# A change to a kernel

A Trainium2 kernel in raw Bass. Each change is traced through the code before it is run; then its result is given, and at the end why.

## The inputs

From the reference program:

~~~python
D_MODEL = 1024
BATCH = 1
SEQ = 512
DEPTH = 1
SSD_EXPAND = 2
D_SSD = SSD_EXPAND * D_MODEL
SSD_HEADDIM = 64
SSD_HEADS = D_SSD // SSD_HEADDIM
SSD_GROUPS = 8
SSD_STATE = 128
SSD_CONV = 4
SSD_CHUNK = 128
D_XBC = D_SSD + 2 * SSD_GROUPS * SSD_STATE
POOL_WINDOWS = (2, 4, 8, 16)
POOL_GROUPS = len(POOL_WINDOWS)
D_POOL = D_MODEL
POOL_GDIM = D_POOL // POOL_GROUPS
N_BRANCHES = 2
SPLIT_OFFSETS = (D_SSD, D_SSD + D_XBC, D_SSD + D_XBC + SSD_HEADS, D_SSD + D_XBC + SSD_HEADS + D_POOL)
D_IN_PROJ = D_SSD + D_XBC + SSD_HEADS + D_POOL + N_BRANCHES * D_MODEL
N_EXPERTS = 64
TOP_K = 8
N_EXPERT_GROUPS = 8
EXPERTS_PER_GROUP = N_EXPERTS // N_EXPERT_GROUPS
TOPK_GROUPS = 4
D_EXPERT = 256
D_SHARED = 256
ROUTED_SCALE = 2.5
MOE_BLOCK = 128
N_ADA = 6
EPS = 1e-6
DEPTH_2 = 2
N_A = DEPTH_2 // 2
N_B = DEPTH_2 - N_A
PLE_DIM = 256
RWKV_HEAD = 64
RWKV_HEADS = D_MODEL // RWKV_HEAD
DECAY_LORA = 64
ICLR_LORA = 64
GN_EPS = 64e-5
DIFF_HEAD = 64
ROPE_DIMS = DIFF_HEAD // 4
def setup_inputs(seed=0):
    out = dict(first_inputs(seed))
    for name, value in second_inputs(seed + 1).items():
        if name != "x":
            out[name + "_2"] = value
    return out
def setup_inputs(seed=0):
    import zlib
    import numpy as np
    out = dict(_drawn_inputs(seed))
    spreads = {}
    factors = {'D_skip': 3.647,
     'ssd_norm_g': 2.738,
     'pool_scale': 2.736,
     'norm_post_2': 3.162,
     'a_lnx_g_2': 3.975,
     'a_lnx_b_2': 2.958,
     'kv_norm_2': 3.965,
     'b_subln_2': 7.096,
     'ple_norm_2': 3.332}
    for name, (base, spread) in spreads.items():
        noise = np.random.default_rng([zlib.crc32(name.encode()), seed]).standard_normal(out[name].shape)
        drawn = base * np.exp(spread * noise) if base else spread * noise
        out[name] = jnp.asarray(drawn.astype(out[name].dtype))
    for name, factor in factors.items():
        out[name] = (out[name] * factor).astype(out[name].dtype)
    return out
~~~

## The kernel

This version passes the check below. Parts that the changes do not touch are left out, as marked.

~~~python
import numpy as np
import concourse.bass as bass
from concourse import mybir
F32 = mybir.dt.float32
I32 = mybir.dt.int32
ALU = mybir.AluOpType
ACT = mybir.ActivationFunctionType
AX = mybir.AxisListType
ds = bass.ds
P, T, D, KD, NT = 128, 512, 1024, 8, 4
HEAD = 64
E_ALL, F_E = 64, 256
# ... lines 13 to 17 left out
class Signal:
    def __init__(self, nc, book, name, by=1, first=0):
        self.sem, self.book, self.name, self.by, self.n = nc.alloc_semaphore(name), book, name, by, 0
        self.known = book.setdefault(name, {})
        self.named = {}
    def tick(self, *key):
        self.n += self.by
        if key:
            assert key not in self.named, (self.name, key)
            self.named[key] = self.n
        return self.sem, self.by
    def at(self, *key):
        if key not in self.named and key not in self.known:
            self.book.setdefault("unknown", set()).add((self.name, key))
        return self.sem, self.named.get(key, self.known.get(key, 1))
    def now(self):
        return self.sem, self.n
    def all(self):
        return self.sem, self.known.get("all", 1)
# ... lines 37 to 40 left out
class Steps:
    def __init__(self, K, name):
        make = lambda e: K.new_signal(f"{name}_{e}", 1)
        self.pe, self.act, self.dve, self.pool = make("products"), make("activations"), make("vectors"), make("pool")
# ... lines 45 to 47 left out
    def at(self, key, i):
        return self.sem, self.first + self.named.get((key,), self.known.get((key,), self.by)) + i * self.known.get("all", self.by)
    def now(self, i):
        return self.sem, self.first + self.n + i * self.known.get("all", self.by)
class TurnSteps:
    def __init__(self, K):
        self.pe, self.act, self.dve = K.new_turns("turn_products", 1), K.new_turns("turn_activations", 1), K.new_turns("turn_vectors", 1)
# ... lines 55 to 117 left out
class Weights:
    N = 6
    def __init__(self, K):
        self.K, self.next = K, 0
        self.slots = [K.sb(f"weights{n}", [P, 2048]) for n in range(self.N)]
        self.arrived = [K.new_signal(f"weights{n}_arrived") for n in range(self.N)]
        self.last = K.book.setdefault("weights_last", {})
    def take(self, n):
        self.next += n
        return self.next - n
    def tile(self, i, rows, cols):
        return self.slots[i % self.N][:, 0:rows * cols].rearrange("p (k n) -> p k n", n=cols)
    def tick(self, i):
        return self.arrived[i % self.N].tick(i)
    def here(self, i):
        return self.arrived[i % self.N].at(i)
    def left(self, i, signal, also=None):
        self.last[i] = signal.name
        inc = signal.tick("w", i)
        if also is not None:
            self.last[also], signal.named["w", also] = signal.name, signal.n
        return inc
# ... lines 140 to 142 left out
class Kernel:
    def __init__(self, nc, book):
        self.nc, self.book, self.signals = nc, book, []
        self.psum = nc.alloc_psum_tensor("psum_all", [P, 8, 512], F32)
        self.held = [None] * 8
        self.W = Weights(self)
        self.consts = self.sb("const_cols", [P, CONST_SMALL])
        self.vec = self.sb("vector_cols", [P, VEC_COLS])
        self.h = self.sb("h", [P, KD, T])
        self.u = self.sb("u", [P, KD, T])
        self.sq_both = self.sb("sq", [P, 2 * T])
        self.sq = [self.sq_both[:, n * T:n * T + T] for n in range(2)]
        self.rstd = self.sb("rstd", [P, T])
        self.mod = self.sb("mod", [P, 48])
        self.c_act = self.sb("c_act", [P, KD])
        self.ada = [self.sb(f"ada_sums{n}", [P, 256]) for n in range(2)]
        self.stat = self.sb("stat", [P, 64])
        self.eps, self.logs, self.log_at = self.stat[:, 24:28], self.stat[:, 40:60], 0
        self.join_w2, self.join_gain = self.stat[:, 8:16], self.stat[:, 28:36]
        self.BIG = 28160
        self.big = self.sb("big", [P, self.BIG])
        self.big_at = 0
    def sb(self, name, shape, dt=F32):
        return self.nc.alloc_sbuf_tensor(name, shape, dt)
    def new_signal(self, name, by=16):
        s = Signal(self.nc, self.book, name, by)
        self.signals.append(s)
        return s
# ... lines 171 to 177 left out
    def carve(self, *shape):
        n = int(np.prod(shape))
        a = self.big[:, self.big_at:self.big_at + n]
        self.big_at += n
        assert self.big_at <= self.BIG, self.big_at
        if len(shape) == 2:
            return a.rearrange("p (a b) -> p a b", b=shape[1])
        if len(shape) == 3:
            return a.rearrange("p (a b c) -> p a b c", b=shape[1], c=shape[2])
        return a
# ... lines 188 to 193 left out
    def bank(self, b, signal, *key):
        if self.held[b] is not None:
            s, k = self.held[b]
            self.nc.tensor.wait_ge(*s.at(*k))
        self.held[b] = signal, key
        return self.psum[:, b, :]
def load(K, i, view):
    if i >= K.W.N:
        K.nc.sync.wait_ge(*K.W.gone(i))
    K.nc.sync.dma_start(K.W.slots[i % K.W.N][:, 0:view.shape[-1]], view).then_inc(*K.W.tick(i))
def two_tiles(K, i, rows, n):
    return K.W.slots[i % K.W.N][:, 0:2 * rows * n].rearrange("p (a k n) -> p a k n", a=2, k=rows)
def products(pe, out, terms):
    for n, (lhsT, rhs) in enumerate(terms):
        last = pe.matmul(out, lhsT, rhs, start=n == 0, stop=n == len(terms) - 1)
    return last
def column_terms(w, j, src, rows=KD):
    return [(w[:, k, j * P:(j + 1) * P], src[:, k, :]) for k in range(rows)]
# ... lines 212 to 215 left out
def tile(a, t):
    return a[:, t * P:(t + 1) * P]
# ... lines 218 to 276 left out
    K.eps_here = q.dve.at("eps")
    act_rstd(K, q, "mix")
def dve_ada(K, q, s, i, after=None):
# ... lines 280 to 299 left out
        at = 32 * (k % 4)
# ... lines 301 to 361 left out
class Ssd:
    def __init__(self, K):
        self.y = K.carve(16, T)
        self.headq, self.cdb = K.carve(4, NT, 32), K.carve(NT, 32)
        self.Dsk = K.carve(32)
        self.pre = [K.carve(T + 3) for _ in range(2)]
        self.post = [K.carve(4, T) for _ in range(2)]
        self.zs = [K.carve(NT, 256) for _ in range(2)]
        self.xs_tok, self.xdt, self.xdec = K.carve(NT, 256), K.carve(NT, 256), K.carve(NT, 256)
        self.B_tok, self.CB, self.prev = K.carve(NT, P), K.carve(NT, P), K.carve(NT, 256)
        self.ss, self.nss = K.carve(NT), K.carve(NT)
        at = K.big_at
        self.W, self.cs_all = K.carve(4, NT, P), K.carve(4, T)
        self.ytok, self.t1 = K.carve(NT, 256), K.carve(NT, 256)
        self.rows = K.big[0:32, at:at + 12 * T].rearrange("p (a b) -> p a b", b=T)
        self.scan = self.CB.rearrange("p a b -> p (a b)")
# ... lines 378 to 418 left out
    A = K.stat[0:32, 18:19]
# ... lines 420 to 473 left out
def ssd_sp(K, A, X, q, qd, w0):
    sp = K.nc.sync
    def weights(g):
# ... lines 477 to 609 left out
        act.activation(X.nss, X.ss, ACT.Ln, scale=1.0 / 256, bias=K.eps[:, 0:1]).then_inc(*q.act.tick())
        act.wait_ge(*q.act.now())
        act.activation(X.nss, X.nss, ACT.Exp, scale=-0.5).then_inc(*q.act.tick("rstd", b))
# ... lines 613 to 705 left out
class Rows:
    def __init__(self, src, extra):
        n = src.shape[1] // 2
        self.a11, self.a21, self.a12, self.a22 = src[:, 0:n, 0:HALF], src[:, 0:n, HALF:T], src[:, n:2 * n, 0:HALF], src[:, n:2 * n, HALF:T]
        self.s1, self.s2, self.s4 = extra
        self.s3 = self.a21
class Columns:
    def __init__(self, b1, b2, extra):
        n = b1.shape[1] // 2
        self.b11, self.b21, self.b12, self.b22 = b1[:, 0:n, :], b1[:, n:2 * n, :], b2[:, 0:n, :], b2[:, n:2 * n, :]
        self.t1, self.t2, self.t4 = (e.rearrange("p (k m) -> p k m", m=P) for e in extra)
        self.t3 = self.b12
# ... lines 718 to 721 left out
class Seven:
    def __init__(self, K, banks):
        self.banks = a, b, c = banks
        self.r1 = K.psum[:, a, 0:HALF]
        self.r4, self.r6 = K.psum[:, b, 0:HALF], K.psum[:, b, HALF:T]
        self.r7, self.r5 = K.psum[:, c, 0:HALF], K.psum[:, c, HALF:T]
def rows_dve(K, q, key, R, src_read=None):
# ... lines 729 to 750 left out
def seven_pe(K, q, n, R, key, B, Z, r1_read, between=None):
# ... lines 752 to 800 left out
class Pooling:
    WINDOWS, PAD = (2, 4, 8, 16), 16
    def __init__(self, K):
        self.mixed, self.work = K.carve(KD, T), K.carve(12 * T)
        at = self.spare_at = K.big_at
        self.inv = [K.carve(T) for _ in range(4)]
        self.xp = [[K.carve(self.PAD + T) for _ in range(2)] for _ in range(2)]
        self.sums = [K.carve(self.PAD + T) for _ in range(2)]
        self.pooled = [K.carve(2, T) for _ in range(4)]
        K.big_at = at
# ... lines 811 to 841 left out
        at = CONST_COLS[f"inv{win}"][0]
# ... lines 843 to 884 left out
class Combine:
    OUTER, LOADS = 4, 36
    def __init__(self, K, Y, X, w0):
        self.K, self.w0 = K, w0
        K.big_at = X.spare_at
        even, odd = K.carve(4 * T), K.carve(6 * T)
        self.merged = K.carve(KD, T)
        self.gate = [[X.work[:, (8 + 2 * j + i) * T:(9 + 2 * j + i) * T] for i in range(2)] for j in range(2)]
        self.wide = [[even[:, 0:2 * T], even[:, 2 * T:4 * T], K.sq_both[:, :]], in_three(odd)]
        self.narrow = [in_three(a[:, 0:3 * T]) for a in (even, odd)]
        self.y_rows = Rows(Y, in_three(X.work, HALF))
        self.u_rows = Rows(K.u, (Y[:, 0:4, 0:HALF], Y[:, 4:8, 0:HALF], Y[:, 8:12, HALF:T]))
        self.mixed_rows = Rows(X.mixed, in_three(X.work[:, 0:6 * T], HALF))
        self.p1, self.p5 = K.rstd[:, 0:HALF], K.rstd[:, HALF:T]
        self.pool_c21, self.pool_c22, self.pool_c12 = (K.sq_both[:, i * HALF:(i + 1) * HALF] for i in range(3))
        self.sets = [Seven(K, (0, 1, 2)), Seven(K, (3, 4, 5))]
# ... lines 901 to 908 left out
        K, loads = self.K, self.loads_of(n)
# ... lines 910 to 931 left out
def combine_ssd_pe(K, C, q, a):
    pe, (first, second) = K.nc.tensor, C.loads_of(a)
    pe.wait_ge(*K.W.here(first))
    pe.wait_ge(*K.W.here(second))
    seven_pe(K, q, a, C.y_rows, "y", C.unit(a), C.sets[a % 2], (q.act, "c11", a)).then_inc(*K.W.left(second, q.pe, first))
def combine_unit_pe(K, C, q, n):
    pe, (i,) = K.nc.tensor, C.loads_of(n)
    pe.wait_ge(*K.W.here(i))
# ... lines 940 to 943 left out
    seven_pe(K, q, n, rows, key, C.unit(n), C.sets[n % 2], r1_read).then_inc(*K.W.left(i, q.pe))
def combine_pe(K, C, q, before):
# ... lines 946 to 949 left out
    pe.wait_ge(*before.act.all())
# ... lines 951 to 961 left out
def combine_act(K, C, q):
    act = K.nc.scalar
    for a in range(C.OUTER):
# ... lines 965 to 967 left out
        act.activation(C.merged[:, 2 * a, 0:HALF], Z.r1, ACT.Copy).then_inc(*q.act.tick("c11", a))
# ... lines 969 to 972 left out
        gate = C.gate[j % 2]
# ... lines 974 to 987 left out
def combine_columns_dve(K, C, q, n):
    dve = K.nc.vector
    for i in C.loads_of(n):
        dve.wait_ge(*K.W.here(i))
# ... lines 992 to 994 left out
def combine_early_dve(K, C, q, before):
    dve = K.nc.vector
    combine_columns_dve(K, C, q, 0)
    dve.wait_ge(*before.act.all())
    rows_dve(K, q, "y", C.y_rows)
def combine_ssd_dve(K, C, q, j):
    dve, gate = K.nc.vector, C.gate[j % 2][0]
# ... lines 1002 to 1005 left out
    gate = C.gate[j % 2]
# ... lines 1007 to 1011 left out
        gate = C.gate[j % 2]
# ... lines 1013 to 1020 left out
def combine_dve(K, C, q, before):
# ... lines 1022 to 1034 left out
    for jj in range(4):
# ... lines 1036 to 1046 left out
            combine_columns_dve(K, C, q, n + 3)
        combine_ssd_dve(K, C, q, 2 * jj + 1)
        if jj == 3:
# ... lines 1050 to 1059 stand in the diff
        if j % 2 == 0:
            pe.wait_ge(*K.W.here(w))
        K.bank(j % 4, q.dve, "h", j)
        for k, (lhsT, rhs) in enumerate(column_terms(K.W.tile(w, KD, 256), j % 2, X.merged)):
            if j == 0:
# ... lines 1065 to 1073 stand in the diff
        dve.wait_ge(*(q.pe.at("out", j) if j % 2 == 0 else q.pe.at("w", w0 + j // 2)))
        dve.scalar_tensor_tensor(K.h[:, j, :], K.psum[:, j % 4, :], K.mod[:, 16 + j:17 + j], K.h[:, j, :],
# ... lines 1076 to 1083 stand in the diff
        act.wait_ge(*q.dve.at("h", j))
        act_square_added(K, q, "ffn", j, K.h[:, j, :])
    act_rstd(K, q, "ffn")
# ... lines 1087 to 1108 left out
ORDER = list(dict.fromkeys(parts_in_order()))
LOAD_OF = {part: i for i, part in enumerate(ORDER)}
LAST_OTHER = max((b, len(parts) - 1) for b, parts in enumerate(BLOCKS) if len(parts) > 1)
LAST_USE = {r: b for b, parts in enumerate(BLOCKS) for r, _, _, _ in parts}
class Moe:
    TURN, AHEAD, RING, LEAD = 12, 8, 12, 6
    def __init__(self, K):
# ... lines 1116 to 1130 left out
        self.x_rows = [K.carve(D) for _ in range(NT)] + self.shared_y
        self.xT = [K.carve(KD, P) for _ in range(2)]
        self.chosenT, self.scoreT = (self.xT[n].rearrange("p a b -> p (a b)")[0:E_ALL, 0:T] for n in range(2))
        self.act, self.hid = [K.carve(F_E) for _ in range(2)], [K.carve(F_E) for _ in range(2)]
        self.hidT = [K.carve(2, P) for _ in range(2)]
        last = K.carve(D)
# ... lines 1137 to 1142 stand in the diff
def part_here(K, r, n):
    i = LOAD_OF[r, n]
    return K.expert_in[i % Moe.RING].at(i)
# ... lines 1146 to 1152 stand in the diff
        load(K, w0 + 1 + n, A["t_shared"][0:P, n * 2048:(n + 1) * 2048])
# ... lines 1154 to 1160 stand in the diff
        elif i >= 6:
            sp.wait_ge(*K.W.gone(next(j for j in range(w0 + 4, w0 + 10) if j % K.W.N == i - 6)))
        e = sp.value_load(K.number[0:1, 2 + r:3 + r], min_val=0, max_val=E_ALL - 1)
        sp.dma_start(X.ring[i % X.RING], A["t_experts"][ds(e * P, P), n * 2048:(n + 1) * 2048]) \
            .then_inc(*K.expert_in[i % X.RING].tick(i))
# ... lines 1166 to 1172 left out
def router_pe(K, X, q, qu, w):
    pe, wt = K.nc.tensor, K.W.tile(w, KD, E_ALL)
    pe.wait_ge(*K.W.here(w))
# ... lines 1176 to 1179 left out
    ins.then_inc(*K.W.left(w, q.pe))
# ... lines 1181 to 1185 left out
def router_act(K, A, X, q, before, w):
    act = K.nc.scalar
    for s in (before.pe, before.act, before.dve):
        act.wait_ge(*s.all())
    act.dma_start(X.bias, A["router_bias"][0].partition_broadcast(P)).then_inc(*K.bias_in.tick("all_in"))
    act.wait_ge(*q.pe.at("w", w))
    act.activation(K.sq[0], K.psum[:, 5, :], ACT.Copy).then_inc(*q.act.tick("score halves"))
# ... lines 1193 to 1200 left out
def router_dve(K, X, q, before):
# ... lines 1202 to 1204 left out
    for s in (before.pe, before.act, before.dve):
        dve.wait_ge(*s.all())
# ... lines 1207 to 1212 left out
    dve.wait_ge(*K.bias_in.at("all_in"))
# ... lines 1214 to 1221 left out
    this = X.gs.unsqueeze(3).to_broadcast([P, NT, G, G])
# ... lines 1223 to 1272 left out
def count_act(K, X, q):
    act = K.nc.scalar
    for name, dst, b in (("chosenT", X.chosenT, 5), ("scoreT", X.scoreT, 4)):
        act.wait_ge(*q.pe.at(name))
        act.activation(dst, K.psum[0:E_ALL, b, :], ACT.Copy).then_inc(*q.act.tick(name))
# ... lines 1278 to 1425 left out
    pe, xT, bank = K.nc.tensor, X.xT[b % 2], b % 2
# ... lines 1427 to 1505 left out
    pool.indirect_dma_start(K.total_rows, bass.IndirectOffsetOnAxis(ap=rows[:, n:n + 1], axis=0), y, None,
                            bounds_check=T - 1, oob_is_err=False, compute_op=ALU.add).then_inc(*K.added.tick(e))
    for i in range(1, len(parts)):
        pool.wait_ge(*(K.added_other.now() if K.added_other.n else K.cleared.at("all_in")))
        pool.indirect_dma_start(K.other_rows, bass.IndirectOffsetOnAxis(ap=rows[:, 2 + i:3 + i], axis=0), y, None,
                                bounds_check=T - 1, oob_is_err=False, compute_op=ALU.add) \
# ... lines 1512 to 1616 left out
def moe_pool(K, X, q, before):
    pool = K.nc.gpsimd
    for s in (before.pe, before.act, before.dve):
        pool.wait_ge(*s.all())
    pool.memset(X.y[0], 0.0).then_inc(*q.pool.tick("zero"))
    pool.wait_ge(*q.pool.at("zero"))
    pool.dma_start(K.other_rows.rearrange("(t p) d -> p t d", p=P), X.y[0].unsqueeze(1).to_broadcast([P, NT, D])) \
        .then_inc(*K.cleared.tick("all_in"))
# ... lines 1625 to 1681 left out
def extra_pe(K, X, q, i):
# ... lines 1683 to 1685 left out
    products(pe, K.psum[:, 7, 0:3], [(X.sel[0][:, t, :], X.rhs[0][:, t, 0:3]) for t in range(NT)]).then_inc(*q.pe.tick("list"))
# ... lines 1687 to 1705 left out
def extra_act(K, X, q, i):
# ... lines 1707 to 1714 left out
    act.activation(X.y[0][:, 0:512], K.psum[:, 2, :], ACT.Copy).then_inc(*q.act.tick("y"))
# ... lines 1716 to 1719 left out
    pool.indirect_dma_start(X.x_rows[0], None, K.u_rows, bass.IndirectOffsetOnAxis(ap=rows[:, 0:1], axis=0)) \
# ... lines 1721 to 1725 left out
    pool.indirect_dma_start(K.total_rows, bass.IndirectOffsetOnAxis(ap=rows[:, 1:2], axis=0), X.y[0], None,
                            compute_op=ALU.add).then_inc(*K.turn_added.tick("added"))
def extra_sp(K, A, X, q, i):
    sp = K.nc.sync
    sp.wait_ge(*q.dve.at("expert", i))
    sp.sem_inc(K.waits_alone, 1)
    e = sp.value_load(K.number[0:1, 1:2], min_val=0, max_val=E_ALL - 1)
    for n in range(3):
        sp.dma_start(K.W.slots[n][:, :], A["t_experts"][ds(e * P, P), n * 2048:(n + 1) * 2048]) \
            .then_inc(*K.turn_weights[n].tick("w"))
def extra_blocks(K, A, X, q, qm, w_last):
    nc = K.nc
    lanes = (nc.tensor, nc.scalar, nc.vector, nc.gpsimd, nc.sync)
    for lane in lanes:
        lane.wait_ge(*qm.dve.all())
    nc.vector.wait_ge(*qm.pe.all())
    nc.vector.wait_ge(*qm.act.all())
    limit = nc.values_load(K.number[0:1, 0:1], min_val=0, max_val=EXTRA)
    with nc.Fori(0, EXTRA, SEVEN) as first:
        with nc.If(first < limit):
            with nc.Fori(0, SEVEN) as n:
# ... lines 1747 to 1749 left out
                extra_sp(K, A, X, q, i)
                extra_pe(K, X, q, i)
                extra_act(K, X, q, i)
# ... lines 1753 to 1758 stand in the diff
    sp.wait_ge(*K.added_other.at(*LAST_OTHER))
    for t in range(NT):
        sp.dma_start(X.x_rows[t], K.other_rows[t * P:(t + 1) * P, :]).then_inc(*K.sums_in[t].tick("in"))
    for n in range(2):
        load(K, w_inputs + n, A["t_rkvg"][n])
    sp.wait_ge(*K.added.at(NB - 1))
    for t in range(NT):
        sp.dma_start(X.x_rows[NT + t], K.total_rows[t * P:(t + 1) * P, :]).then_inc(*K.sums_in[NT + t].tick("in"))
# ... lines 1767 to 1816 left out
def join_act(K, q):
    act = K.nc.scalar
    for k in range(KD):
# ... lines 1820 to 1822 left out
        act.activation(K.sq[k % 2][:, :], K.h[:, k, :], ACT.Square, scale=D ** -0.5).then_inc(*q.act.tick("square", k))
    join_root(K, q, "next", 5, K.stat[:, 36:37])
def join_root(K, q, name, b, eps):
# ... lines 1826 to 1829 left out
    act.activation(K.rstd[:, :], K.psum[:, b, :], ACT.Ln, bias=eps).then_inc(*q.act.tick(f"{name} ln"))
    act.wait_ge(*q.act.now())
    act.activation(K.rstd[:, :], K.rstd[:, :], ACT.Exp, scale=-0.5).then_inc(*q.act.tick(f"{name} rstd"))
# ... lines 1833 to 1842 left out
class Inputs:
    def __init__(self, K):
        first = K.carve(KD, T)
        self.out = [K.carve(T) for _ in range(4)]
        self.dx = K.carve(KD, T)
        second, third = K.carve(KD, T), K.carve(KD, T)
        self.mix = {R_: second, K_: third, W_: first, A_: third, V_: second, G_: first}
        self.small = K.carve(T)
        self.columns = [in_three(K.carve(3 * T)) for _ in range(2)]
        extras = [in_three(K.carve(6 * T), HALF) for _ in range(2)]
        self.rows = {c: Rows(self.mix[c], extras[n]) for c, n in ((R_, 0), (K_, 1), (V_, 0))}
        self.p1, self.p5 = K.sq_both[:, 0:HALF], K.sq_both[:, HALF:T]
        self.sets = [Seven(K, (0, 1, 2)), Seven(K, (3, 4, 5))]
def inputs_sp(K, A, w0):
# ... lines 1857 to 1862 left out
    K.nc.sync.dma_start(K.W.slots[i % K.W.N][0:HEAD, 0:D], A["a_w2_2"][0]).then_inc(*K.W.arrived[i % K.W.N].tick())
    K.nc.sync.dma_start(K.W.slots[i % K.W.N][HEAD:P, 0:D], A["a_a2_2"][0]).then_inc(*K.W.tick(i))
# ... lines 1865 to 1867 left out
def inputs_pe(K, X, q, w0, XP, qp):
    pe = K.nc.tensor
    def product(c, j, k):
# ... lines 1871 to 1873 left out
        if k == KD - 1:
            ins.then_inc(*(q.pe.tick("out", c, j) if j % 2 == 0 else K.W.left(w, q.pe)))
    def seven(n, between=None):
        c, m = SEVENS[n]
        w = w0 + LOAD_AT[c] + m
        pe.wait_ge(*K.W.here(w))
        if c != R_:
            pe.wait_ge(*q.dve.at("mix", c, KD - 1))
        seven_pe(K, q, n, X.rows[c], c, inputs_unit(K, X, w0, n), X.sets[n % 2], (q.act, "c11", n), between) \
            .then_inc(*K.W.left(w, q.pe))
    for n in range(2):
        pe.wait_ge(*K.W.here(w0 + n))
# ... lines 1886 to 1894 left out
    for c in (W_, A_):
        pe.wait_ge(*K.W.here(w0 + LOAD_AT[c]))
    for k in range(KD):
        for n, c in enumerate((W_, A_)):
# ... lines 1899 to 1901 left out
            if k == KD - 1:
                ins.then_inc(*K.W.left(w0 + LOAD_AT[c], q.pe))
    w = w0 + SECOND_AT
    def small(j):
        if j == 0:
            pe.wait_ge(*K.W.here(w))
            for c in (W_, A_):
                pe.wait_ge(*q.act.at("small", c))
        for n, c in enumerate((W_, A_)):
            K.bank(6 + n, q.act, "out", c, j)
            pe.matmul(K.psum[:, 6 + n, :], K.W.slots[w % K.W.N][half(n), j * P:(j + 1) * P], X.small[half(n), :],
                      start=True, stop=True) \
                .then_inc(*(q.pe.tick("out", c, j) if (c, j) != (A_, KD - 1) else K.W.left(w, q.pe)))
    for m in range(1, 4):
        seven(FIRST_V + m, lambda step: small(3 * (m - 1) + step) if 3 * (m - 1) + step < KD else None)
    for j in range(KD):
        if j % 2 == 0:
            pe.wait_ge(*K.W.here(w0 + LOAD_AT[G_] + j // 2))
# ... lines 1920 to 1934 left out
def inputs_act(K, A, X, q, before, w0, scratch, XP, qp):
# ... lines 1936 to 1949 left out
    def seven(n):
# ... lines 1951 to 1958 left out
        act.activation(X.out[i % 4][:, 0:HALF], Z.r1, ACT.Copy).then_inc(*q.act.tick("c11", n))
# ... lines 1960 to 1978 left out
    at = CONST_COLS["scan64"][0]
# ... lines 1980 to 1990 left out
def inputs_dve(K, X, q, before, w0):
    dve = K.nc.vector
    def normed(k):
        dve.scalar_tensor_tensor(K.u[:, k, :], K.h[:, k, :], K.join_gain[:, k:k + 1], K.rstd[:, :], ALU.mult, ALU.mult) \
# ... lines 1995 to 2003 left out
    def columns(n):
        c, m = SEVENS[n]
        dve.wait_ge(*K.W.here(w0 + LOAD_AT[c] + m))
# ... lines 2007 to 2009 left out
    def seven(n):
        c, m = SEVENS[n]
        i = STORE_AT[c, 2 * m]
        for other in (i, i + 1):
            dve.wait_ge(*K.out_stored[other % 4].at(*STORES[other - 4]))
        even, odd = X.out[i % 4], X.out[(i + 1) % 4]
        seven_dve(K, X, q, n, X.sets[n % 2], seven_event(q, w0, n), even[:, HALF:T], odd[:, HALF:T], odd[:, 0:HALF])
    dve.wait_ge(*before.act.at("next rstd"))
    normed(0)
    for k in range(KD):
        if k + 1 < KD:
            normed(k + 1)
# ... lines 2022 to 2030 left out
    dve.wait_ge(*before.act.at("final rstd"))
    for k in range(KD):
        dve.scalar_tensor_tensor(K.h[:, k, :], K.h[:, k, :], K.col("final_norm_g", k), K.rstd[:, :], ALU.mult, ALU.mult) \
# ... lines 2034 to 2060 left out
class Pairs:
    def __init__(self, K):
# ... lines 2063 to 2067 left out
        K.big_at = GATE_COLS + STORE_COLS
        self.ins, self.gate = [K.carve(5, T) for _ in range(2)], [K.carve(T) for _ in range(2)]
# ... lines 2070 to 2080 left out
        self.M, self.MT, self.N, self.NT, self.X, self.O16, self.O32, self.ak = spare[0:8]
# ... lines 2082 to 2541 left out
    act.activation(X.Ep, X.L, ACT.Exp, scale=-SLOW).then_inc(*q.act.tick("Ep", p))
# ... lines 2543 to 2550 left out
    act.activation(X.En, X.L, ACT.Exp, scale=SLOW).then_inc(*q.act.tick("En", p))
# ... lines 2552 to 2556 left out
    act.activation(X.Em, X.Em, ACT.Exp, scale=-SLOW).then_inc(*q.act.tick("Em", p))
# ... lines 2558 to 2570 left out
    act.activation(X.rl, X.rl, ACT.Exp, scale=-0.5).then_inc(*q.act.tick("length", p))
# ... lines 2572 to 2584 left out
    act.activation(X.yf, X.dv, ACT.Square, scale=HEAD ** -0.5).then_inc(*q.act.tick("y2", p))
# ... lines 2586 to 2598 left out
    act.activation(X.gs, X.gs, ACT.Exp, scale=-0.5).then_inc(*q.act.tick("sd", p))
# ... lines 2600 to 2604 left out
    act.activation(X.dv, X.dv, ACT.Identity, scale=K.col("a_lnx_g_2", p), bias=K.col("a_lnx_b_2", p)).then_inc(*q.act.tick("gain", p))
# ... lines 2606 to 2636 left out
def mask_dve(K, X, q, p, name, key, dst, mask, part=None):
# ... lines 2638 to 2949 left out
def pair_sp(K, X, q, q_in, w_in, scratch):
    sp = K.nc.sync
    sp.wait_ge(*q_in.pe.at("w", w_in + SECOND_AT))
    sp.wait_ge(*q_in.dve.at("mix", G_, KD - 1))
    for i in range(STORE_AT[G_, 0] - 4, STORE_AT[G_, 0]):
        sp.wait_ge(*K.out_stored[i % 4].at(*STORES[i]))
    for p in range(KD + 1):
        if p < KD:
            if p >= 2:
                sp.wait_ge(*q.pe.at("tv", p - 2))
                for name in ("kk", "kk2", "rate"):
                    sp.wait_ge(*q.act.at(name, p - 2))
                for name in ("L before", "k2", "be start", "rh", "rk", "rkv"):
                    sp.wait_ge(*q.dve.at(name, p - 2))
            sp.dma_start(X.ins[p % 2], scratch[p, :, 0:5, :]).then_inc(*K.ins_in[p % 2].tick(p))
        if p >= 1:
            if p >= 3:
                sp.wait_ge(*q.dve.at("out", p - 3))
            sp.wait_ge(*K.out_stored[STORE_AT[G_, p - 1] % 4].at(G_, p - 1))
            sp.dma_start(X.gate[(p - 1) % 2], scratch[p - 1, :, G_IN, :]).then_inc(*K.gate_in[(p - 1) % 2].tick(p - 1))
# ... lines 2970 to 2976 stand in the diff
        self.K, self.q, self.w0, self.src, self.row_ready, self.banks, self.made = K, q, w0, src, row_ready, banks, 0
    def pe(self, here, n):
        K, pe, cols = self.K, self.K.nc.tensor, len(self.banks)
        for i in range(self.made, self.made + n if here else self.made):
            k, j = divmod(i, cols)
            w = self.w0 + j // 2
            if k == 0:
                pe.wait_ge(*K.W.here(w))
# ... lines 2985 to 2989 left out
            if k == KD - 1:
                ins.then_inc(*(self.q.pe.tick("out", j) if j % 2 == 0 else K.W.left(w, self.q.pe)))
# ... lines 2992 to 2994 left out
    def bank(self, j):
        return self.banks[j] if j < len(self.banks) else j % min(len(self.banks), 4)
def early_sp(K, w_out, w0):
    for i in range(EARLY_LOADS):
# ... lines 2999 to 3007 stand in the diff
    for j in range(len(early.banks), KD):
        w, b = w0 + j // 2, early.bank(j)
        if j % 2 == 0:
            pe.wait_ge(*K.W.here(w))
        K.bank(b, q.act, "out", j)
        products(pe, K.psum[:, b, :], column_terms(K.W.tile(w, KD, 256), j % 2, early.src)) \
# ... lines 3014 to 3031 stand in the diff
        for k in range(KD):
            if j == 0:
                pe.wait_ge(*q.dve.at("h post", k))
# ... lines 3035 to 3042 stand in the diff
    if more:
        for k in range(KD):
            pe_sum(K, q, "pre", k)
def after_act(K, A, X, n, q, early, before, w0, more):
# ... lines 3047 to 3053 stand in the diff
        act.wait_ge(*q.act.now())
# ... lines 3055 to 3061 stand in the diff
        if j:
            act.wait_ge(*q.dve.at("gated", j - 1))
            act_square_added(K, q, "ple", j - 1, X.out[:, j - 1, :])
    act.wait_ge(*q.dve.at("gated", KD - 1))
# ... lines 3066 to 3072 left out
def add_normed_dve(K, X, q, name, gain, at):
    dve = K.nc.vector
    dve.wait_ge(*q.dve.now())
    for k in range(KD):
        dve.tensor_tensor(X.out[:, k, :], X.out[:, k, :], K.rstd[:, :], ALU.mult).then_inc(*q.dve.tick())
# ... lines 3078 to 3080 left out
def after_dve(K, X, n, q, w0, more):
    dve = K.nc.vector
    for j in range(1, KD - 1):
        dve_add_square(K, q, "post", j)
    K.nc.vector.wait_ge(*q.act.at("post", "rstd"))
# ... lines 3086 to 3093 stand in the diff
    add_normed_dve(K, X, q, "ple", "ple_norm_2", KD * n)
    if more:
        K.nc.vector.wait_ge(*q.act.at("pre", "rstd"))
class Attention:
    def __init__(self, K):
        self.o = K.carve(KD, T)
        self.hk = K.carve(KD, T)
        self.cos, self.sin = K.carve(T), K.carve(T)
        self.lq, self.lam = K.carve(4, HEAD), K.carve(8)
        self.q, self.k, self.v, self.gate = ([K.carve(T) for _ in range(2)] for _ in range(4))
        self.turned, self.of, self.sq = K.carve(T), K.carve(T), K.carve(T)
        self.probs = [K.carve(T) for _ in range(4)]
        self.pT = [K.carve(T) for _ in range(2)]
        self.st = K.carve(4, 2, 4)
def attention_sp(K, A, w0):
    for h in range(KD):
        load(K, w0 + 2 * h, A["t_qg"][h])
        load(K, w0 + 2 * h + 1, A["t_kv"][h])
# ... lines 3112 to 3120 left out
def turn_probs_pe(K, X, q, h, qb):
    pe, pr = K.nc.tensor, X.probs[2 * (qb % 2)]
    pe.wait_ge(*q.dve.at("probs", h, qb))
    K.bank(5, q.act, "pT", h, qb)
    transposes(K, [(tile(K.psum[:, 5, :], kb), tile(pr, kb)) for kb in range(qb + 1)]).then_inc(*q.pe.tick("pT", h, qb))
def mixed_pe(K, X, q, h, qb):
    pe = K.nc.tensor
    pe.wait_ge(*q.act.at("pT", h, qb))
    if qb == 0:
        K.bank(4, q.dve, "of", h)
    products(pe, tile(K.psum[:, 4, :], qb), [(tile(X.v[h % 2], kb), tile(X.pT[qb % 2], kb)) for kb in range(qb + 1)]) \
# ... lines 3132 to 3151 left out
def first_head_pe(K, X, q, w0):
    pe, wq, wk = K.nc.tensor, two_tiles(K, w0, KD, P), two_tiles(K, w0 + 1, KD, P)
    pe.wait_ge(*K.W.here(w0))
# ... lines 3155 to 3160 left out
    products(pe, K.psum[:, 7, :], column_terms(wq[:, 1], 0, K.u)).then_inc(*K.W.left(w0, q.pe))
    rope_pe(K, X, q, 0, "q", X.q[0])
    pe.wait_ge(*K.W.here(w0 + 1))
# ... lines 3164 to 3171 left out
    values_pe(K, X, q, 0, wk[:, 1], (2, 3)).then_inc(*K.W.left(w0 + 1, q.pe))
def first_head_act(K, X, q, w0):
    act = K.nc.scalar
    act.wait_ge(*q.pe.at("q", 0))
    act.activation(X.q[0], K.psum[:, 6, :], ACT.Copy, scale=HEAD ** -0.5).then_inc(*q.act.tick("q", 0))
# ... lines 3177 to 3179 left out
    act.activation(X.k[0], K.psum[:, 5, :], ACT.Copy).then_inc(*q.act.tick("k", 0))
    act.wait_ge(*q.pe.at("w", w0 + 1))
    act.activation(X.v[0], K.psum[:, 7, :], ACT.Copy).then_inc(*q.act.tick("v", 0))
def attention_pe(K, X, q, s, w0, early):
# ... lines 3184 to 3189 left out
    if front:
        pe.wait_ge(*K.W.here(w0 + 2 * f))
# ... lines 3192 to 3201 left out
    if front:
        pe.wait_ge(*K.W.here(w0 + 2 * f + 1))
# ... lines 3204 to 3222 left out
    if front:
        project_pe(K, q, f, "gate", 7, wq[:, 1], K.u, 1).then_inc(*K.W.left(w0 + 2 * f, q.pe))
# ... lines 3225 to 3251 left out
    act.activation(X.sq, X.of, ACT.Square, scale=P ** -0.5).then_inc(*q.act.tick("o2", h))
# ... lines 3253 to 3257 left out
    act.activation(X.sq, X.sq, ACT.Exp, scale=-0.5).then_inc(*q.act.tick("o rstd", h))
def attention_act(K, A, X, q, s, w0):
# ... lines 3260 to 3287 left out
    if front:
        act.wait_ge(*q.pe.at("w", w0 + 2 * f + 1))
        act.activation(X.v[f % 2], K.psum[:, 7, :], ACT.Copy).then_inc(*q.act.tick("v", f))
# ... lines 3291 to 3320 left out
def head_norm_dve(K, X, q, h):
    dve = K.nc.vector
    dve.wait_ge(*q.act.at("o rstd", h))
# ... lines 3324 to 3334 left out
        dve.tensor_copy(X.of, K.psum[:, 4, :]).then_inc(*q.dve.tick("of", h - 1))
# ... lines 3336 to 3351 left out
def attention_start_act(K, A, X, q, before):
    act = K.nc.scalar
    for s in (before.pe, before.act, before.dve):
        act.wait_ge(*s.all())
    for n, (dst, name) in enumerate(((X.cos, "cos"), (X.sin, "sin"))):
        at = CONST_COLS[name][0]
# ... lines 3358 to 3362 left out
def attention_start_dve(K, X, q, before):
    dve = K.nc.vector
    for s in (before.pe, before.act, before.dve):
        dve.wait_ge(*s.all())
    for dst, name, at in ((K.u, "norm_pre_2", KD), (X.hk, "kv_norm_2", 0)):
# ... lines 3368 to 3382 left out
def first_mixer(K, A):
    q0, qd, q1, q2, q3, q4 = (Steps(K, n) for n in "start decay ssd pool comb mixed".split())
    w = K.W.take(8)
# ... lines 3386 to 3391 left out
    X = Ssd(K)
    wd, w, w_pool = K.W.take(1), K.W.take(24), K.W.take(8)
    load(K, wd, A["t_dt"][0])
# ... lines 3395 to 3398 left out
    K.nc.vector.wait_ge(*K.dskip_in.at("all_in"))
# ... lines 3400 to 3407 left out
    K.big_at = 16 * T
    Y = X.y
    X = Pooling(K)
# ... lines 3411 to 3414 left out
    C = Combine(K, Y, X, K.W.take(Combine.LOADS))
    combine_sp(K, A, C)
    combine_pe(K, C, q3, q2)
# ... lines 3418 to 3439 stand in the diff
    join_dve(K, q)
    join_act(K, q)
    return q, w_inputs
def recurrence(K, A, before, w):
    q, qp = Steps(K, "rin"), Steps(K, "pair")
    K.big_at = 0
    X = Inputs(K)
    K.big_at = 0
# ... lines 3448 to 3450 left out
    inputs_act(K, A, X, q, before, w, K.scratch, XP, qp)
    inputs_dve(K, X, q, before, w)
    X = XP
# ... lines 3454 to 3460 stand in the diff
        pair_pe(K, X, qp, s, early)
        if s > 0:
            pair_act(K, X, qp, s)
        pair_dve(K, X, qp, s)
    for s in (qp.pe, qp.act, qp.dve):
        K.nc.sync.wait_ge(*s.all())
    return qp, early
def after(K, A, n, w_out, early, before, more):
    q, X, w = early.q, After(K), early.w0
# ... lines 3470 to 3473 left out
    return q
def attend(K, A, before):
    q = Steps(K, "att")
# ... lines 3477 to 3483 stand in the diff
    attention_start_dve(K, X, q, before)
    first_head_pe(K, X, q, w)
    first_head_act(K, X, q, w)
# ... lines 3487 to 3493 left out
def build_program(nc, A, out, book):
    K = Kernel(nc, book)
    K.vec_in, K.ones_in, K.consts_in, K.cs_out, K.cs_in = (K.new_signal(n) for n in ("vec_in", "ones_in", "consts_in", "cs_out", "cs_in"))
    K.x_in = [K.new_signal(f"x_in{n}") for n in range(4)]
    K.scan_in, K.dskip_in, K.inv_in, K.bias_in = (K.new_signal(n) for n in ("scan_in", "dskip_in", "inv_in", "bias_in"))
    K.u_stored, K.added = K.new_signal("u_stored"), K.new_signal("rows_added")
    K.shared_stored = K.new_signal("shared_stored")
    K.gathered = [K.new_signal(f"gathered{n}") for n in range(Moe.AHEAD)]
    K.out_stored = [K.new_signal(f"out_stored{n}") for n in range(4)]
# ... lines 3503 to 3508 stand in the diff
    K.expert_in = [K.new_signal(f"expert_in{n}") for n in range(Moe.RING)]
    K.rows = [K.sb(f"rows{n}", [P, 5], I32) for n in range(Moe.TURN)]
    K.number = K.sb("numbers", [P, 2 + E_ALL], I32)
    K.cs_dram = nc.dram_tensor("ssd_sums", [32, T], F32, kind="Internal").ap()
    K.u_rows = nc.dram_tensor("u_rows", [T, D], F32, kind="Internal").ap()
    K.other_rows = nc.dram_tensor("other_rows", [T, D], F32, kind="Internal").ap()
    K.added_other, K.cleared = K.new_signal("other_rows_added"), K.new_signal("other_rows_cleared")
# ... lines 3516 to 3523 stand in the diff
    q, early = attend(K, A, q)
    K.big_at = KD * T
    q = after(K, A, 1, A["t_b_out"], early, q, False)
    for k in range(0, KD, 2):
        nc.sync.wait_ge(*q.dve.at("h ple", k + 1))
        nc.sync.dma_start(out[:, k:k + 2, :], K.h[:, k:k + 2, :]).then_inc(*K.stored.tick(k))
    nc.sync.wait_ge(*K.stored.at(KD - 2))
# ... lines 3531 to 3533 left out
def kernel(**inputs):
# ... lines 3535 to 3542 left out
    def experts(gate, up, down):
        one = lambda a, b, c: np.concatenate([tiles(a, F_E)[0], tiles(b, F_E)[0], tiles(c, D)[0]], axis=1)
        return np.concatenate([one(*e) for e in zip(gate, up, down)])
# ... lines 3546 to 3551 left out
    arrays = {
        "vectors": np.concatenate(columns, axis=1), "shape_consts": CONSTS, "x_t": by_channel(a32["x"][0]),
        "p_t": np.stack([by_channel(a32["p_2"][n, 0]) for n in range(2)]),
# ... lines 3555 to 3565 left out
        "t_ple": np.concatenate([tiles(w, D) for w in a32["ple_w_2"]]),
        "t_ple_gate": np.concatenate([tiles(w, 256) for w in a32["ple_gate_2"]]),
# ... lines 3568 to 3576 left out
        A = {name.removeprefix("in_"): nc.dram_tensor(name, a.shape, F32, kind="ExternalInput").ap()
             for name, a in arrays.items()}
# ... lines 3579 to 3582 left out
~~~

## The check

Each version is built for the chip and then run in the instruction-level simulator with its race detector on. The run must end, and the outputs must be finite and agree with the reference within bounds. A version can fail by a data race, a semaphore race, a deadlock, NaN or inf, wrong values, a read of memory that it has not written, or a refusal by the build. The simulator fills memory that was never written with NaN and refuses most reads of bytes that still belong to an earlier tile.

## Change 1, to the kernel above

~~~diff
--- before.py
+++ after.py
@@ -1050,10 +1050,38 @@
             dve.wait_ge(*q.pe.at("ada", 23))
             dve.tensor_tensor(K.mod[:, 16:48], K.psum[:, 6, 0:32], K.col("b_ada", 16, 32), ALU.add).then_inc(*q.dve.tick("mod"))
         combine_pool_dve(K, C, q, n + 2)
+class Embedding:
+    def __init__(self, K, n, weights, p, out):
+        self.n, self.out = n, out
+        self.weights = weights.rearrange("p (k n) -> p k n", n=D)
+        self.p = p.rearrange("p (k n) -> p k n", n=T)
+        self.arrived, self.stored = K.embed_in[n], K.embed_stored[n]
+    def load_sp(self, K, A):
+        K.nc.sync.dma_start(self.weights.rearrange("p k n -> p (k n)"), A["t_ple"][self.n]).then_inc(*self.arrived.tick("weights"))
+        K.nc.sync.dma_start(self.p, A["p_t"][self.n]).then_inc(*self.arrived.tick("all_in"))
+    def product_pe(self, K, q, j, bank, reader):
+        K.bank(bank, reader, "embed", j)
+        products(K.nc.tensor, K.psum[:, bank, :], column_terms(self.weights, j, self.p, 2)).then_inc(*q.pe.tick("embed", j))
+    def copy_dve(self, K, q, j, bank):
+        K.nc.vector.wait_ge(*q.pe.at("embed", j))
+        K.nc.vector.tensor_copy(self.out[:, j, :], K.psum[:, bank, :]).then_inc(*q.dve.tick("embed", j))
+    def copy_act(self, K, q, j, bank):
+        act = K.nc.scalar
+        act.wait_ge(*q.pe.at("embed", j))
+        act.activation(self.out[:, j, :], K.psum[:, bank, :], ACT.Copy).then_inc(*q.act.tick("embed", j))
+EMBED_BANK = (4, 5, 0, 1, 2, 3, 6, 4)
 def residual_sp(K, A, w0):
     for i in range(4):
         load(K, w0 + i, A["t_out"][i])
-def residual_pe(K, X, q, before, w0):
+def embed_sp(K, A, E, combined):
+    K.nc.sync.wait_ge(*combined.pe.all())
+    E.load_sp(K, A)
+def embed_store_sp(K, E, q):
+    sp = K.nc.sync
+    for j in range(KD):
+        sp.wait_ge(*q.dve.at("embed", j))
+        sp.dma_start(K.embedded[E.n, :, j, :], E.out[:, j, :]).then_inc(*E.stored.tick(j))
+def residual_pe(K, X, q, before, w0, E):
     pe = K.nc.tensor
     for j in range(KD):
         w = w0 + j // 2
@@ -1065,9 +1093,15 @@
                 pe.wait_ge(*before.dve.at("merged", k))
             ins = pe.matmul(K.psum[:, j % 4, :], lhsT, rhs, start=k == 0, stop=k == KD - 1)
         ins.then_inc(*(q.pe.tick("out", j) if j % 2 == 0 else K.W.left(w, q.pe)))
+    pe.wait_ge(*E.arrived.at("all_in"))
+    for j in range(2):
+        E.product_pe(K, q, j, EMBED_BANK[j], q.dve)
     pe_added_sum(K, q, "ffn", KD - 2)
+    E.product_pe(K, q, 2, EMBED_BANK[2], q.dve)
     pe_last_sum(K, q, "ffn", KD - 1)
-def residual_dve(K, q, before, w0):
+    for j in range(3, KD):
+        E.product_pe(K, q, j, EMBED_BANK[j], q.dve)
+def residual_dve(K, q, before, w0, E):
     dve = K.nc.vector
     dve.wait_ge(*before.dve.at("mod"))
     for j in range(KD):
@@ -1076,8 +1110,12 @@
                                  ALU.mult, ALU.add).then_inc(*q.dve.tick("h", j))
         if 1 <= j < KD - 1:
             dve_add_square(K, q, "ffn", j)
-    K.nc.vector.wait_ge(*q.act.at("ffn", "rstd"))
+    for j in range(2):
+        E.copy_dve(K, q, j, EMBED_BANK[j])
+    dve.wait_ge(*q.act.at("ffn", "rstd"))
     modulated_dve(K, q, "norm_ffn_g", 32)
+    for j in range(2, KD):
+        E.copy_dve(K, q, j, EMBED_BANK[j])
 def residual_act(K, q):
     act = K.nc.scalar
     for j in range(KD):
@@ -1137,6 +1175,7 @@
         self.act += [last[:, n * F_E:n * F_E + F_E] for n in (0, 1)]
         self.hid += [last[:, n * F_E:n * F_E + F_E] for n in (2, 3)]
         self.y = [K.carve(D) for _ in range(2)] + [last, K.sq_both[:, :]]
+        self.ring_at = K.big_at
         self.ring = [K.carve(2048) for _ in range(6)] + [slot[:, :] for slot in K.W.slots]
     def part(self, r, n, rows, cols):
         return self.ring[LOAD_OF[r, n] % self.RING][:, 0:rows * cols].rearrange("p (k n) -> p k n", n=cols)
@@ -1146,7 +1185,7 @@
 def part_left(q, i):
     r, n = ORDER[i]
     return q.pe.at(("gate", "gate up", "down")[n], LAST_USE[r])
-def moe_sp(K, A, X, q, w0):
+def moe_sp(K, A, X, q, before, E, w0):
     sp = K.nc.sync
     load(K, w0, A["t_router"][0])
     for n in range(3):
@@ -1154,7 +1193,9 @@
     for t in range(NT):
         sp.wait_ge(*q.act.at("row", t, 1))
         sp.dma_start(K.u_rows[t * P:(t + 1) * P, :], X.x_rows[t]).then_inc(*K.u_stored.tick(t))
+    embed_store_sp(K, E, before)
     sp.wait_ge(*q.dve.at("order"))
+    sp.wait_ge(*E.stored.at(KD - 1))
     for i, (r, n) in enumerate(ORDER):
         if i >= X.RING:
             sp.wait_ge(*part_left(q, i - X.RING))
@@ -1753,6 +1794,25 @@
                 extra_dve(K, X, q, i)
                 extra_pool(K, X, q, i)
     nc.vector.drain().then_inc(*K.turns_over.tick("all over"))
+def next_embed_sp(K, A, X, q, E):
+    sp = K.nc.sync
+    for i in (len(ORDER) - X.RING, len(ORDER) - X.RING + 1):
+        assert i % X.RING == i - len(ORDER) + X.RING
+        sp.wait_ge(*part_left(q, i))
+    E.load_sp(K, A)
+def next_embed_pe(K, X, q, E):
+    K.nc.tensor.wait_ge(*E.arrived.at("all_in"))
+    for j in range(KD):
+        E.product_pe(K, q, j, j, q.act)
+def next_embed_act(K, X, q, E, q_moe):
+    act = K.nc.scalar
+    for i in range(len(ORDER) - X.RING + 2, len(ORDER) - X.RING + 4):
+        act.wait_ge(*part_left(q_moe, i))
+    for j in range(KD):
+        E.copy_act(K, q, j, j)
+    for j in range(0, KD, 2):
+        act.wait_ge(*q.act.at("embed", j + 1))
+        act.dma_start(K.embedded[E.n, :, j:j + 2, :], E.out[:, j:j + 2, :]).then_inc(*E.stored.tick(j))
 def join_sp(K, A, X, w_inputs):
     sp = K.nc.sync
     sp.wait_ge(*K.turns_over.at("all over"))
@@ -2970,7 +3030,7 @@
 class After:
     def __init__(self, K):
         self.out = K.carve(KD, T)
-        self.pT = K.carve(2, T)
+        self.embedded = K.carve(KD, T)
         self.sig = [K.carve(T) for _ in range(2)]
 class EarlyOut:
     def __init__(self, K, q, w0, src, row_ready, banks):
@@ -2999,9 +3059,8 @@
         load(K, w0 + i, w_out[i])
 def after_sp(K, A, n, w_out, w0):
     load(K, w0 + EARLY_LOADS, w_out[EARLY_LOADS])
-    load(K, w0 + 4, A["t_ple"][n])
     for i in range(4):
-        load(K, w0 + 5 + i, A["t_ple_gate"][4 * n + i])
+        load(K, w0 + 4 + i, A["t_ple_gate"][4 * n + i])
 def after_pe(K, X, q, early, w0, more):
     pe = K.nc.tensor
     early.rest_pe()
@@ -3014,18 +3073,8 @@
             .then_inc(*(q.pe.tick("out", j) if j % 2 == 0 else K.W.left(w, q.pe)))
     pe_added_sum(K, q, "post", KD - 2)
     pe_last_sum(K, q, "post", KD - 1)
-    wp = K.W.tile(w0 + 4, 2, D)
-    pe.wait_ge(*K.W.here(w0 + 4))
-    pe.wait_ge(*K.pT_in.at(w0))
-    def embed(j):
-        K.bank(2 + j % 5, q.dve, "gated", j)
-        products(pe, K.psum[:, 2 + j % 5, :], column_terms(wp, j, X.pT, 2)) \
-            .then_inc(*(q.pe.tick("embed", j) if j < KD - 1 else K.W.left(w0 + 4, q.pe)))
-    embed(0)
-    embed(1)
-    embed(2)
     for j in range(KD):
-        w = w0 + 5 + j // 2
+        w = w0 + 4 + j // 2
         if j % 2 == 0:
             pe.wait_ge(*K.W.here(w))
         K.bank(j % 2, q.act, "gate", j)
@@ -3035,8 +3084,6 @@
             ins = pe.matmul(K.psum[:, j % 2, :], K.W.tile(w, KD, 256)[:, k, j % 2 * P:(j % 2 + 1) * P], K.h[:, k, :],
                             start=k == 0, stop=k == KD - 1)
         ins.then_inc(*(q.pe.tick("gate", j) if j % 2 == 0 else K.W.left(w, q.pe)))
-        if j + 3 < KD:
-            embed(j + 3)
     pe_added_sum(K, q, "ple", KD - 3)
     pe_last_sum(K, q, "ple", KD - 2)
     pe_last_sum(K, q, "ple", KD - 1)
@@ -3047,7 +3094,8 @@
     act = K.nc.scalar
     for s in before:
         act.wait_ge(*s.all())
-    act.dma_start(X.pT, A["p_t"][n]).then_inc(*K.pT_in.tick(w0))
+    act.wait_ge(*K.embed_stored[n].all())
+    act.dma_start(X.embedded, K.embedded[n]).then_inc(*K.pT_in.tick(w0))
     for j in range(KD):
         act.wait_ge(*(q.pe.at("out", j) if j % 2 == 0 else q.pe.at("w", w0 + j // 2)))
         act.activation(X.out[:, j, :], K.psum[:, early.bank(j), :], ACT.Copy).then_inc(*q.act.tick("out", j))
@@ -3055,7 +3103,7 @@
         act_square_added(K, q, "post", j, X.out[:, j, :])
     act_rstd(K, q, "post")
     for j in range(KD):
-        act.wait_ge(*(q.pe.at("gate", j) if j % 2 == 0 else q.pe.at("w", w0 + 5 + j // 2)))
+        act.wait_ge(*(q.pe.at("gate", j) if j % 2 == 0 else q.pe.at("w", w0 + 4 + j // 2)))
         if j >= 2:
             act.wait_ge(*q.dve.at("gated", j - 2))
         act.activation(X.sig[j % 2], K.psum[:, j % 2, :], ACT.Sigmoid).then_inc(*q.act.tick("gate", j))
@@ -3086,8 +3134,9 @@
     add_normed_dve(K, X, q, "post", "norm_post_2", KD * n)
     for j in range(KD):
         dve.wait_ge(*q.act.at("gate", j))
-        dve.wait_ge(*(q.pe.at("embed", j) if j < KD - 1 else q.pe.at("w", w0 + 4)))
-        dve.tensor_tensor(X.out[:, j, :], X.sig[j % 2], K.psum[:, 2 + j % 5, :], ALU.mult).then_inc(*q.dve.tick("gated", j))
+        if j == 0:
+            dve.wait_ge(*K.pT_in.at(w0))
+        dve.tensor_tensor(X.out[:, j, :], X.sig[j % 2], X.embedded[:, j, :], ALU.mult).then_inc(*q.dve.tick("gated", j))
         if 2 <= j < KD - 1:
             dve_add_square(K, q, "ple", j - 1)
     K.nc.vector.wait_ge(*q.act.at("ple", "rstd"))
@@ -3418,22 +3467,31 @@
     combine_act(K, C, q3)
     combine_dve(K, C, q3, q2)
     w = K.W.take(4)
+    at = lambda a, n: K.big[:, a:a + n]
+    E = Embedding(K, 0, at(16 * T, 4 * T), at(20 * T, 2 * T), at(36 * T, 8 * T).rearrange("p (k t) -> p k t", t=T))
     residual_sp(K, A, w)
-    residual_pe(K, C, q4, q3, w)
-    residual_dve(K, q4, q3, w)
+    embed_sp(K, A, E, q3)
+    residual_pe(K, C, q4, q3, w, E)
+    residual_dve(K, q4, q3, w, E)
     residual_act(K, q4)
-    return q4
-def experts(K, A, before):
+    return q4, E
+def experts(K, A, before, E):
     q, qx = Steps(K, "moe"), TurnSteps(K)
     K.big_at = 0
     X, w = Moe(K), K.W.take(4)
-    moe_sp(K, A, X, q, w)
+    assert 36 * T >= X.ring_at and X.ring_at + 12288 >= 44 * T
+    moe_sp(K, A, X, q, before, E, w)
     moe_pe(K, X, q, before, w)
     moe_act(K, A, X, q, before, w)
     moe_dve(K, X, q, before, w)
     moe_pool(K, X, q, before)
+    E = Embedding(K, 1, X.ring[0], X.ring[1][:, 0:2 * T], K.big[:, X.ring_at + 8 * T:X.ring_at + 16 * T].rearrange("p (k t) -> p k t", t=T))
+    next_embed_sp(K, A, X, q, E)
+    q_moe = q
     extra_blocks(K, A, X, qx, q, w)
     q = Steps(K, "join")
+    next_embed_pe(K, X, q, E)
+    next_embed_act(K, X, q, E, q_moe)
     w_inputs = K.W.take(INPUT_LOADS)
     join_sp(K, A, X, w_inputs)
     join_pe(K, X, q)
@@ -3454,7 +3512,7 @@
     pair_sp(K, X, qp, q, w, K.scratch)
     K.nc.vector.wait_ge(*q.pe.at("w", w + SECOND_AT))
     K.nc.vector.tensor_scalar(X.one_minus, K.col("a_k_a_2", 0, KD), -1.0, 1.0, ALU.mult, ALU.add).then_inc(*qp.dve.tick("one minus"))
-    q_after, w_after = Steps(K, "after0"), K.W.take(9)
+    q_after, w_after = Steps(K, "after0"), K.W.take(8)
     early_sp(K, A["t_a_out"], w_after)
     early = EarlyOut(K, q_after, w_after, K.u, lambda k: qp.dve.at("out", k), (0, 1, 2, 3))
     for s in range(KD + 3):
@@ -3477,7 +3535,7 @@
     K.big_at = 0
     X, w = Attention(K), K.W.take(16)
     attention_sp(K, A, w)
-    q_after, w_after = Steps(K, "after1"), K.W.take(9)
+    q_after, w_after = Steps(K, "after1"), K.W.take(8)
     early_sp(K, A["t_b_out"], w_after)
     early = EarlyOut(K, q_after, w_after, X.o, lambda k: q.dve.at("o", k), (6, 7))
     attention_start_act(K, A, X, q, before)
@@ -3503,6 +3561,8 @@
     K.ins_in = [K.new_signal(f"pair_in{n}") for n in range(2)]
     K.gate_in = [K.new_signal(f"pair_gate_in{n}") for n in range(2)]
     K.pT_in, K.rope_in, K.lambda_in, K.stored = (K.new_signal(n) for n in ("pT_in", "rope_in", "lambda_in", "h_stored"))
+    K.embed_in, K.embed_stored = ([K.new_signal(f"embed_{n}{i}") for i in range(2)] for n in ("in", "stored"))
+    K.embedded = nc.dram_tensor("embedded", [2, P, KD, T], F32, kind="Internal").ap()
     K.turn_gathered, K.turn_added = K.new_turns("turn_gathered", 16, 0), K.new_turns("turn_added", 16, 0)
     K.turn_weights = [K.new_turns(f"turn_weights{n}") for n in range(3)]
     K.turns_over, K.waits_alone = K.new_signal("turns_over", 1), nc.alloc_semaphore("waits_alone")
@@ -3516,8 +3576,8 @@
     K.sums_in = [K.new_signal(f"sums_in{n}") for n in range(2 * NT)]
     K.total_rows = nc.dram_tensor("total_rows", [T + P, D], F32, kind="Internal").ap()
     K.scratch = nc.dram_tensor("rwkv_inputs", [KD, P, 6, T], F32, kind="Internal").ap()
-    q = first_mixer(K, A)
-    q, w = experts(K, A, q)
+    q, E = first_mixer(K, A)
+    q, w = experts(K, A, q, E)
     q, early = recurrence(K, A, q, w)
     K.big_at = 0
     q = after(K, A, 0, A["t_a_out"], early, q, True)
~~~

### Trace

1. Hunks in order.
 - `Embedding`, `EMBED_BANK`, `embed_sp`, `embed_store_sp`: new load, product, PSUM copy and DRAM store.
 - `residual_pe`, `residual_dve`: eight products into banks 4,5,0,1,2,3,6,4, copied by DVE.
 - `Moe.ring_at`; `moe_sp` stores embedding 0 and waits on it.
 - `next_embed_sp/pe/act`: embedding 1 on ring slots 0 to 3, banks 0 to 7, stored from the ACT queue.
 - `After`: `pT` becomes `embedded` [P,8,512]; `after_sp/pe/act/dve` drop the product and shift weight indices from +5 to +4.
 - `first_mixer`, `experts`: wiring; `W.take(9)` becomes 8 twice.
 - `build_program`: signals `embed_in0/1`, `embed_stored0/1`, DRAM `embedded`.

2. Space for embedding 0. `Pooling` starts at 16T: `mixed` 16T to 24T, `work` 24T to 36T, so `spare_at` is 36T. `Combine` carves `even` 36T to 40T, `odd` 40T to 46T, `merged` 46T to 54T. Weights take 16T to 20T, `p` 20T to 22T, `out` 36T to 44T. Does the load overwrite live `mixed`? `embed_sp` waits `combined.pe.all()`; the DVE row sums that read `mixed` feed those products, so they precede them. `merged` is not touched. `out` covers column operands; DVE copies wait `q.pe.at("embed", j)`, and matmuls complete in program order, so the earlier reads are over.

3. Residual engines by hand. The arrival signal counts 16, then 32; PE waits 32, so both DMAs landed whatever their order. Embed 0 and 1 go to banks 4 and 5, behind the `merged` waits of j = 0. Embed 2 waits bank 0's holder `("h", 4)`; embeds 3, 4, 5 wait h 5, 6, 7. Embed 7 reuses bank 4 and waits `embed 0`. DVE copies 0 and 1 before `act.at("ffn", "rstd")`, and PE reaches `pe_last_sum` needing only `h` work before that. Is there a cycle? No: copy 0 needs product 0, which needs only SP and the earlier mixer. The sum's bank is in left-out lines. The old `After` used 0, 1 and 2 to 6 beside the same sum helpers, which is consistent with bank 7 and not shown to clash.

4. Embedding 0 store. `embed_store_sp` waits each DVE copy, then eight DMAs bring `E.stored` to 128. `sp.wait_ge(*E.stored.at(KD - 1))` waits the full 128 before ring loads. Partial completion of several DMAs cannot meet it. The assert puts 36T to 44T inside the six carved ring slots. The weights at 8192 to 11264 lie below the ring, and `router_act`, `router_dve` and `moe_pool` wait `before.pe.all()`, which now counts the embed products. This region closes.

5. Embedding 1 source slots. The three parts of 64 experts make 192 loads; i = 180 and 181 give slots 0 and 1, matching the assert. SP waits their last PE uses, then loads. ACT waits 182 and 183 before writing slots 2 and 3. Shapes: 2048 is 2 by 1024, 1024 is 2 by 512, 4096 is 8 by 512. Writers and readers of the operands agree.

6. Embedding 1 PSUM. `next_embed_pe` follows `extra_blocks`, whose ACT copies bank 2 in each turn. It waits `E.arrived` and the recorded holders but not `turns_over`. Could a last turn still read? That depends on `limit`, on the loop's behaviour and on left-out turn lines. If `limit` is zero, nothing is at risk. This stays possible, not established. Whether `join_pe` consults `K.held` is also left out.

7. Embedding 1 output. `next_embed_act` issues `act.dma_start(K.embedded[E.n, :, j:j + 2, :], E.out[:, j:j + 2, :])` four times; the semaphore ends at 64. Its waits on `embed` j+1 order the copy before the DMA. Who waits for the DMA to have read `E.out` before those bytes are reused? The only waits on `embed_stored[1]` can be in changed code: `after_act` has `act.wait_ge(*K.embed_stored[n].all())`, for n = 1 in the second layer, far later. `embed_stored[0]` is waited in `moe_sp`.

8. Reuse of those bytes. `recurrence` sets `K.big_at = 0` and builds `Inputs`: `first` 0 to 8T, `out` to 12T, `dx` to 20T, `second` to 28T, `third` to 36T, `small` to 37T, `columns` to 43T, extras to 55T. That is 28160 elements, all of `big`. `E.out` is `ring_at + 4096` to `ring_at + 8192`. The capacity gives `ring_at` at most 28160 - 12288 = 15872, and the assert gives at least 10240. So `out` lies between 14336 and 24064, always over `third` or `columns`, and possibly `second` or the extras.

9. Order of the overwrite. `inputs_dve` starts with `dve.wait_ge(*before.act.at("next rstd"))`. ACT ticks this after it issued the four stores. Does it close the gap? It orders the ACT copies and the issue of the DMAs only. "DMA: Bandwidth & Descriptors" in the Trainium skill says the ordering available is the DMA's completion semaphore at its full increment; issuing proves nothing about the read. DVE then writes mixes and, in `columns(n)`, the column operands, after waits on weight signals that are unrelated.

10. Could another wait cover it indirectly? `join_sp` waits `turns_over`, `added_other` and `added`; none counts this store. Left-out join lines are unchanged and cannot name the new signal. None of the waits in step 9 counts a later completion on the ACT queue. The gap stays open with zero extra turns too.

11. After. `embedded` fills 8T to 16T, loaded behind `before` being over; `after_dve` waits `pT_in` at j = 0 before its first read. `w0 + 4 + j // 2` reaches w0 + 7, inside `take(8)`. `gate` and `gated` pair as before. For n = 0, SP's stores were complete before the experts. These close.

12. Weighing. The embedding 1 store reads SBUF that the recurrence's DVE work overwrites, with no completion wait between them on any schedule. The bank overlap after the extra turns is only possible. In time the store may well finish first, so values could be right, but the accesses are unordered. The forecast is a data race on `big`.

Verdict before the run: it fails with a data race (chance of passing: 12 in 100).

### Result

The version failed with a data race.

~~~text
RaceCondition: Single-core race (core 0)
WRITE(big) without proper synchronization with prior op READ(big) that updates embed_stored1 to 16, but this WRITE only waited on embed_stored1 >= 0. The prior op is SDMA packets on HWDGE queue of Activation (qActDynamicHW) engines 0,1,2,3,4,5,6,7,8,9,10,11,12,13,14,15 (#15 on engine 0).
Prior Instruction I-14622 : ACT DMACopy wait:S[join_activations]>=2 out=[dt.float32@embedded_set+524288:[[4096, 128], [1, 1024]]] in=[dt.float32@big_set+19399:[[28160, 128], [1, 1024]]] queue=qActDynamicHW mode=Copy oob_is_err=True cce_op=AluOpType.bypass single_packet=False ant_dge_precooked=True  update:S[embed_stored1]+=16
Current Instruction I-15846 : DVE TensorTensor wait:S[weights3_arrived]>=240 out=[dt.float32@big_set+18944:[[28160, 128], [1, 512]]] in=[dt.float32@weights3_set+128:[[2048, 128], [256, 4], [1, 128]], dt.float32@weights3_set:[[2048, 128], [256, 4], [1, 128]]] op=AluOpType.subtract  update:S[rin_vectors]++1
~~~

## Trying a fix

Steps 7 to 9 found it. The prior READ is the store from `E.out` at 19399, counted by `embed_stored1`; the WRITE is `rin_vectors` subtracting into column operands at 18944 to 19456. DVE needs the full store count before any recurrence write; `inputs_dve` is its printed entry.

~~~diff
--- before.py
+++ after.py
@@ -2076,4 +2076,5 @@
         seven_dve(K, X, q, n, X.sets[n % 2], seven_event(q, w0, n), even[:, HALF:T], odd[:, HALF:T], odd[:, 0:HALF])
     dve.wait_ge(*before.act.at("next rstd"))
+    dve.wait_ge(*K.embed_stored[1].all())
     normed(0)
     for k in range(KD):
~~~

`all()` is 64 after the four stores, so every read of `E.out` is over before DVE writes `columns` or the extras. The stores need no DVE work from the recurrence, so no cycle appears. Later writers of those bytes likely wait on DVE or PE work behind this line. The larger `embedded` tile in `After` may still hide a second fault, since the first run stopped earlier. Chance of passing: 85 in 100.

The patched version passed the check.

The run confirms that the added order is enough for the check; the patched version was not run on a chip. It cures the fault. "before any recurrence write" is too wide: only writes into the store's source bytes need the wait. The patch gives up overlapping the stores with DVE's normalisation and mixing, which write elsewhere. The forecast's "Later writers" rested on left-out lines.

## Why change 1 failed

The deciding rule comes from the skill page "DMA: Bandwidth & Descriptors": only the full semaphore increment shows that a DMA is over. Before the change these ring columns took expert loads and were read by PE, so no outgoing DMA of embedding 1 had to be waited for. A chip has the same missing order, so a late store could send overwritten columns to DRAM. How often that would happen was not run.

The trace in hindsight. The trace's forecast was right, and steps 7 to 10 decided it.

Step 8's "possibly `second`" is false: `second` ends at 28T = 14336, and the lowest possible start of `out` is 14336. The report's 19399 is `ring_at + 4096`, so `ring_at` is 15303, and the source lies over `columns` and the extras.

Step 11's "`embedded` fills 8T to 16T" is true only for n = 0. For n = 1, `K.big_at = KD * T` puts it at 16T to 24T.

Step 4's "below the ring" did not follow from the assert, which allows 10240; 15303 confirms it. Step 3's "needs only SP and the earlier mixer" is too narrow: on PE, product 0 follows the `out` products, and those for j = 4 to 7 wait for DVE's `h` 0 to 3. DVE ticks all of these before copy 0, so that wait makes no cycle. The same step's "needing only `h` work" is too narrow as well: PE also waits for `E.arrived` before `pe_last_sum`. Steps 3, 5 and 6 rested partly on left-out lines. The patched version keeps step 6's possible PSUM overlap, and the check reported no fault there.

To carry over. When a change stores a buffer by DMA, check that each compute engine that later writes the source bytes is ordered, directly or through other waits, behind the store's full completion count, not just behind the issuing engine's later ticks. A DMA that writes there needs the same, unless the order within one ring already puts its write after the read.
